# A change to a kernel

A Trainium2 kernel in raw Bass. Each change is traced through the code before it is run; then its result is given, and at the end why.

## The inputs

From the reference program:

~~~python
D_MODEL = 1024
BATCH = 1
SEQ = 128
DEPTH = 1
DEC_BATCH = 1
DEC_SEQ = 1024
PAST_LEN = 256
GRID_W = 64
MIX_WIDTH = D_MODEL
HG_WIDTH = MIX_WIDTH // 2
HG_HEAD_DIM = 128
HG_HEADS = HG_WIDTH // HG_HEAD_DIM
ATT_WIDTH = MIX_WIDTH - HG_WIDTH
HEAD_DIM = 64
N_HEADS = ATT_WIDTH // HEAD_DIM
N_KV_HEADS = 2
KV_WIDTH = N_KV_HEADS * HEAD_DIM
IN_WIDTH = 5 * HG_WIDTH + ATT_WIDTH + 2 * KV_WIDTH
D_FF = 128 * ((8 * D_MODEL // 3 + 127) // 128)
CHUNK = 16
Q_BLOCK = 128
ROPE_THETA = 10000.0
N_MOD = 9
ALPHA = (2.0 * DEPTH) ** 0.25
BETA = (8.0 * DEPTH) ** -0.25
LN_EPS = 1e-6
RMS_EPS = 1e-6
f32 = jnp.float32
kernel_name = "hymba_hgrn2_gqa_macaron_deepnorm_prefix_dit_step"
_drawn_inputs = setup_inputs
def setup_inputs(seed: int = 0) -> dict:
    key = jax.random.key(seed)
    ks = jax.random.split(key, 24)
    nrm = lambda k, shape, scale: scale * jax.random.normal(k, shape, f32)
    d = D_MODEL
    col_scale = jnp.ones((IN_WIDTH,), f32)
    col_scale = col_scale.at[HG_WIDTH:2 * HG_WIDTH].set(BETA).at[IN_WIDTH - KV_WIDTH:].set(BETA)
    return {
        "x_prompt": nrm(ks[0], (BATCH, SEQ, d), 1.0),
        "x_sample": nrm(ks[1], (DEC_BATCH, DEC_SEQ, d), 1.0),
        "cache_k": nrm(ks[2], (DEC_BATCH, DEPTH, PAST_LEN, N_KV_HEADS, HEAD_DIM), 1.0),
        "cache_v": nrm(ks[3], (DEC_BATCH, DEPTH, PAST_LEN, N_KV_HEADS, HEAD_DIM), 0.5),
        "state_hgrn_fwd": nrm(ks[4], (DEC_BATCH, DEPTH, HG_HEADS, HG_HEAD_DIM, HG_HEAD_DIM), 0.5),
        "state_hgrn_bwd": nrm(ks[5], (DEC_BATCH, DEPTH, HG_HEADS, HG_HEAD_DIM, HG_HEAD_DIM), 0.5),
        "c": nrm(ks[6], (DEC_BATCH, d), 1.0),
        "c_ctx": nrm(ks[7], (d,), 1.0),
        "w_mod": nrm(ks[8], (DEPTH, d, N_MOD * d), 0.5 * d ** -0.5),
        "b_mod": nrm(ks[9], (DEPTH, N_MOD * d), 0.02),
        "w_ffn1_in": nrm(ks[10], (DEPTH, d, 2 * D_FF), BETA * d ** -0.5),
        "w_ffn1_out": nrm(ks[11], (DEPTH, D_FF, d), BETA * D_FF ** -0.5),
        "w_ffn2_in": nrm(ks[12], (DEPTH, d, 2 * D_FF), BETA * d ** -0.5),
        "w_ffn2_out": nrm(ks[13], (DEPTH, D_FF, d), BETA * D_FF ** -0.5),
        "w_in": nrm(ks[14], (DEPTH, d, IN_WIDTH), d ** -0.5) * col_scale,
        "w_out": nrm(ks[15], (DEPTH, MIX_WIDTH, d), BETA * MIX_WIDTH ** -0.5),
        "q_norm_g": 1.0 + nrm(ks[16], (DEPTH, HEAD_DIM), 0.05),
        "k_norm_g": 1.0 + nrm(ks[17], (DEPTH, HEAD_DIM), 0.05),
        "hg_norm_g": 1.0 + nrm(ks[18], (DEPTH, HG_WIDTH), 0.05),
        "lb_logits_fwd": nrm(ks[19], (DEPTH + 1, HG_WIDTH), 0.5),
        "lb_logits_bwd": nrm(ks[20], (DEPTH + 1, HG_WIDTH), 0.5),
        "ln_g": 1.0 + nrm(ks[21], (DEPTH, 3, d), 0.05),
        "ln_b": nrm(ks[22], (DEPTH, 3, d), 0.02),
    }
def setup_inputs(seed=0):
    import zlib
    import numpy as np
    out = dict(_drawn_inputs(seed))
    spreads = {}
    factors = {'cache_k': 8.0,
     'cache_v': 8.0,
     'state_hgrn_fwd': 8.0,
     'state_hgrn_bwd': 8.0,
     'w_ffn1_in': 3.286,
     'w_ffn1_out': 3.288,
     'w_ffn2_in': 3.384,
     'w_ffn2_out': 3.376,
     'q_norm_g': 8.0,
     'hg_norm_g': 8.0}
    for name, (base, spread) in spreads.items():
        noise = np.random.default_rng([zlib.crc32(name.encode()), seed]).standard_normal(out[name].shape)
        drawn = base * np.exp(spread * noise) if base else spread * noise
        out[name] = __import__('jax').numpy.asarray(drawn.astype(out[name].dtype))
    for name, factor in factors.items():
        out[name] = (out[name] * factor).astype(out[name].dtype)
    return out
~~~

## The kernel

This version passes the check below. Parts that the changes do not touch are left out, as marked.

~~~python
from contextlib import ExitStack
import numpy as np
import concourse.bass as bass
from concourse import mybir
ALU = mybir.AluOpType
ACT = mybir.ActivationFunctionType
F32 = mybir.dt.float32
F16 = mybir.dt.float16
F32R = mybir.dt.float32r
I32 = mybir.dt.int32
AX_X = mybir.AxisListType.X
P = 128
D = 1024
KT = D // P
N_LAT, N_CTX = 1024, 128
TOK = N_LAT + N_CTX
NT = TOK // P
CTX_T = N_LAT // P
CH = 384
NCH = TOK // CH
# ... lines 21 to 23 left out
GB = 2
NG = NB // GB
HGW = 512
HGH = 4
NH, NKV, DH = 8, 2, 64
# ... lines 29 to 35 left out
EXPONENT = 0x7F800000
FULL = 2.0 ** -14
TINY = 1e-30
SCAN = 32
NSC = TOK // SCAN
LSC = N_LAT // SCAN
C_BMOD, C_LNG, C_LNB, C_C, C_CCTX, C_LBF, C_LBB, C_HGN, C_END = 0, 72, 96, 120, 128, 136, 144, 152, 156
# ... lines 43 to 49 stand in the diff
    def __call__(self, name, shape, dt=F32):
        size = int(np.prod(shape[1:])) * (2 if dt == F16 else 4)
        t = self.nc.alloc_sbuf_tensor_at(name, shape, dt, offset=self.at)
        self.at += (size + 31) // 32 * 32
        assert self.at <= self.nc.sbuf_usable_end, (name, self.at, self.nc.sbuf_usable_end)
        return t
class Chain:
    def __init__(self, eng, sem):
        self.eng, self.sem, self.n = eng, sem, 0
# ... lines 59 to 62 left out
class LoopChain(Chain):
    def begin(self, i, per, before=0):
# ... lines 65 to 69 left out
    def end(self):
# ... lines 71 to 77 left out
def largest(nc, out, x):
    return nc.vector.tensor_reduce(out, x, AX_X, ALU.max, apply_absolute_value=True)
class Feed:
    def __init__(self, K, ctx, nc, tag, src, tmp, banks, scale_i, shift_i, chunks=((0, 3), (3, 6), (6, 9))):
        self.K, self.nc, self.src, self.tmp, self.banks = K, nc, src, tmp, banks
        self.scale_i, self.shift_i, self.chunks = scale_i, shift_i, chunks
        sem = lambda n: K.semaphore(f"{tag}_{n}")
        self.turned, self.affine, self.hi, self.lo = sem("turned"), sem("affine"), sem("feed_hi"), sem("feed_lo")
# ... lines 86 to 98 left out
    def scale_pieces(self, act, c, *pieces):
        K, nc, nb = self.K, self.nc, len(self.banks)
        a0, wide = self.chunks[c][0] * P, (self.chunks[c][1] - self.chunks[c][0]) * P
        cuts = [(0, wide, 0)] if self.chunks[c][1] < NT else [(0, wide - P, 0), (wide - P, wide, 1)]
        for k in pieces:
# ... lines 104 to 107 left out
            for a, b, v in cuts:
                last = nc.scalar.activation(self.tmp[n % 2][:, a:b], self.banks[n % nb][:, a:b], ACT.Identity,
                                            bias=K.mod[:, self.shift_i * KT + k, v:v + 1],
                                            scale=K.mod[:, self.scale_i * KT + k, v:v + 1])
# ... lines 112 to 114 left out
    def scale(self, act, chunks=None):
# ... lines 116 to 118 left out
        K, nc = self.K, self.nc
# ... lines 120 to 127 left out
class Modulation:
# ... lines 129 to 132 left out
    def __init__(self, K, nc, place, banks):
        self.K, self.nc = K, nc
        sem = lambda n: K.semaphore(f"mod_{n}")
        self.rows1, self.rows2 = place("param_rows_1", [P, P]), place("param_rows_2", [C_END - P, P])
        self.silu = place("silu_cond", [P, KT, 2])
        self.pick = place("row_pick", [P, 2, 4, 4])
        self.row = place("gate_row", [4, 512])
        self.ncol = place("mod_scratch", [P, 16, 2])
        self.bounds = place("mod_bounds", [P, 8])
        self.ring_at = place.at
        self.ring = [place(f"w_mod_{i}", [P, 2, D]) for i in range(4)]
        self.acc = place("mod_sums", [P, 2, D])
        self.base = place("mod_row_base", [P, D])
        tmp = [place(f"mod_tmp_{i}", [P, CH]) for i in range(2)]
        self.feed = Feed(K, None, nc, "mod", K.Y, tmp, banks[4:7], 1, 0)
        self.p_col, self.p_mod, self.p_spread = banks[0], banks[1], banks[2]
        self.p_late, self.p_row, self.p_bound = banks[7][:, 3 * P:3 * P + 64], banks[6], banks[7][:, 3 * P:4 * P]
        self.rows_in, self.ident_ok, self.cols_t, self.cols_ok, self.silu_ok = (
            sem(n) for n in ("rows_in", "ident_ok", "cols_turned", "cols_ok", "silu_ok"))
        self.w_in = [sem(f"w_in_{i}") for i in range(4)]
        self.w_used, self.chain, self.mod_ok, self.x_in = (sem(n) for n in ("w_used", "chain", "mod_ok", "x_in"))
        self.bound_ok, self.bound_spread = sem("bounds_ready"), sem("bounds_spread")
        self.base_zero, self.base_in, self.picked, self.stepped = (
            sem(n) for n in ("row_base_zeroed", "row_base_loaded", "row_pick", "stepped"))
        self.summed, self.row_copied, self.row_out, self.late_read, self.late_ok = (
            sem(n) for n in ("summed", "row_copied", "rows_stored", "late_columns_read", "late_scaled"))
        self.w_mod = K.w_mod[0].rearrange("(k p) n -> p k n", p=P)
    def load_parameters(self, sp):
        K, rows1, rows2 = self.K, self.rows1, self.rows2
# ... lines 162 to 178 left out
    def load_late(self, sp, n):
        m, k = self.ORDER[n // 4], 2 * (n % 4)
        if n < 4:
            sp.wait_ge(self.w_used, n + 5)
        else:
            sp.wait_ge(self.stepped, 4 * (n - 3))
        sp.dma_start(self.ring[n % 4][:], self.w_mod[:, k:k + 2, m * D:(m + 1) * D]).then_inc(self.w_in[n % 4], 16)
# ... lines 186 to 199 left out
        nc, K = self.nc, self.K
        link = Chain(gp, self.picked)
# ... lines 202 to 211 left out
        nc, K = self.nc, self.K
# ... lines 213 to 253 left out
        K = self.K
# ... lines 255 to 267 left out
        nc, K = self.nc, self.K
        self.link = link = Chain(dve, self.chain)
# ... lines 270 to 278 left out
        nc, K, link, bounds = self.nc, self.K, self.link, self.bounds
# ... lines 280 to 314 left out
        nc, K, M, link, bounds, ncol = self.nc, self.K, self.K.mod, self.link, self.bounds, self.ncol
# ... lines 316 to 341 left out
        nc, K, link, bounds = self.nc, self.K, self.link, self.bounds
# ... lines 343 to 349 left out
class Projections:
    CHUNKS = ((0, 1), (1, 3), (3, 6), (6, 9))
    W, NP, NH10 = 256, 3, NH + NKV
    def __init__(self, K, nc, place, banks, ring_at, odd_at, out_at):
        self.K, self.nc = K, nc
        W, NP, NH10 = self.W, self.NP, self.NH10
        sem = lambda n: K.semaphore(f"qkv_{n}")
        fixed = lambda name, shape, at, dt=F32: nc.alloc_sbuf_tensor_at(name, shape, dt, offset=at)
        self.raw = [fixed(f"qkv_w_raw_{m}", [P, KT, W], ring_at + 8192 * m) for m in range(NP)]
# ... lines 359 to 361 left out
        self.part = [fixed(f"ffn1_gated_{i}", [P, D], out_at + 4096 * i) for i in range(2)]
# ... lines 363 to 366 left out
        self.gate = place("ffn1_gate_rows", [P, 2, D])
        self.rmax, self.wmax, self.wq, self.ws, self.winv = (
            place(f"qkv_w_{n}", [P, NP]) for n in ("row_max", "max", "unit", "scale", "inverse"))
        self.st, self.mv, self.rs = place("ffn1_stats", [P, 2, 6]), place("ffn1_meanvar", [P, NT, 2]), place("ffn1_rstd", [P, NT])
        self.ss, self.half = place("qkv_square_sums", [P, NT, NH10]), place("minus_half", [P, NH10])
        tmp = [fixed(f"qkv_feed_{i}", [P, CH], ring_at + 8192 + 1536 * i) for i in range(2)]
        self.feed = Feed(K, None, nc, "qkv", K.Y, tmp, banks[0:3], 4, 3, self.CHUNKS)
        self.banks, self.p_spread = [banks[3], banks[7]], banks[6]
        self.raw_in, self.w_max, self.w_spread, self.w_scale, self.w_hi, self.w_lo = (
            sem(n) for n in ("w_loaded", "w_max", "w_max_spread", "w_scaled", "w_hi", "w_lo"))
        self.gates, self.res, self.res_used = sem("gates_loaded"), [sem("residual_even"), sem("residual_odd")], sem("residual_used")
# ... lines 378 to 384 left out
        wv = self.K.w_mix[0].rearrange("(k p) n -> p k n", p=P)
# ... lines 386 to 400 left out
        K = self.K
# ... lines 402 to 419 left out
        nc, K, feed, W = self.nc, self.K, self.feed, self.W
# ... lines 421 to 478 left out
        nc, K, W, feed = self.nc, self.K, self.W, self.feed
# ... lines 480 to 522 left out
        nc, link = self.nc, self.link
# ... lines 524 to 533 left out
        self.link = Chain(dve, self.chain)
# ... lines 535 to 541 left out
    def vector(self, dve, py, hq, y_ready, y_added, done):
        nc, K, Y, feed, link, NH10 = self.nc, self.K, self.K.Y, self.feed, self.link, self.NH10
# ... lines 544 to 558 left out
        def unit(t):
            dve.wait_ge(self.bn, t + 1)
            dve.wait_ge(self.rstd, t + 1)
            nc.vector.tensor_scalar(Y[:, t, :], Y[:, t, :], self.mv[:, t, 0:1], self.rs[:, t:t + 1],
                                    ALU.subtract, ALU.mult).then_inc(self.z, 1)
# ... lines 564 to 566 left out
        def turned(t):
# ... lines 568 to 575 left out
            A, B = self.ra[:].rearrange("p (h d) -> p h d", d=DH), self.rb[:].rearrange("p (h c s e) -> p h c s e", h=NH10, c=2, s=2)
# ... lines 577 to 637 left out
    def pool(self, gp):
        nc = self.nc
        link = Chain(gp, self.pchain)
        link(nc.gpsimd.memset(self.half[:], -0.5))
        def norm_root(t):
            gp.wait_ge(self.bn, t + 1)
            link(nc.gpsimd.tensor_scalar(self.rs[:, t:t + 1], self.mv[:, t, 1:2], EPS, None, ALU.add))
            nc.gpsimd.tensor_tensor(self.rs[:, t:t + 1], self.rs[:, t:t + 1], self.half[:, 0:1], ALU.pow).then_inc(self.rstd, 1)
        def qk_root(t):
            gp.wait_ge(self.summed, t + 1)
            link(nc.gpsimd.tensor_scalar(self.ss[:, t, :], self.ss[:, t, :], 1.0 / DH, EPS, ALU.mult, ALU.add))
            nc.gpsimd.tensor_tensor(self.ss[:, t, :], self.ss[:, t, :], self.half[:], ALU.pow).then_inc(self.qk_rstd, 1)
# ... lines 650 to 654 left out
        norm_root(6)
        norm_root(7)
        norm_root(8)
# ... lines 658 to 683 stand in the diff
            sem(n) for n in ("w_hi", "w_lo", "o_hi", "o_lo", "y_ready", "y_taken"))
# ... lines 685 to 697 stand in the diff
        sp.dma_start(self.bB[:], K.ln_b[1:2, :].broadcast_to([P, D])).then_inc(self.affine_rows, 16)
    def load_residual(self, sp, t):
        if t >= 2:
            sp.wait_ge(self.res_used, t - 1)
        sp.dma_start(self.xs[t % 2][:], self.K.x1_rows(t)).then_inc(self.res[t % 2], 16)
# ... lines 703 to 721 stand in the diff
            for k in pieces:
# ... lines 723 to 731 stand in the diff
            unit(t, 1)
            if c == 0:
                win_spread(1)
            turn(c, 0, 1)
            unit(t + 1, 0)
# ... lines 737 to 742 left out
        pe.wait_ge(main.affine, 2 * KT)
# ... lines 744 to 746 left out
        self.feeds[1].turn_piece(pe, 0, k)
    def wait_columns(self, pe, c):
        pe.wait_ge(self.feeds[c // 2].lo, KT * (c % 2 + 1))
# ... lines 750 to 786 stand in the diff
        dve.wait_ge(self.rows, 64)
        dve.wait_ge(self.affine_rows, 32)
        for rows in (self.gR, self.bR, self.gB, self.bB):
            link(nc.vector.tensor_scalar(rows[:], rows[:], ALPHA, None, ALU.mult))
        dve.wait_ge(self.o_lo, KT)
    def residual(self, dve, t):
# ... lines 793 to 795 left out
        dve.wait_ge(self.res[t % 2], 16 * (t // 2 + 1))
        self.link(nc.vector.tensor_tensor(xs[:], xs[:], self.gR[:], ALU.mult))
        self.link(nc.vector.tensor_tensor(xs[:], xs[:], self.bR[:], ALU.add))
    def gated(self, dve, t, *halves):
        for half in halves:
            u, cols = 2 * t + half, slice(half * 512, (half + 1) * 512)
            dve.wait_ge(self.y_ready, u + 1)
            self.nc.vector.scalar_tensor_tensor(self.K.Y[:, t, cols], self.py[u % 3], self.oq[:], self.gate[:, int(t == CTX_T), cols],
                                                ALU.mult, ALU.mult).then_inc(self.y_taken, 1)
    def sums(self, dve, t):
        nc, Y = self.nc, self.K.Y
        dve.wait_ge(self.y_taken, 2 * t + 2)
        nc.vector.tensor_tensor(Y[:, t, :], Y[:, t, :], self.xs[t % 2][:], ALU.add).then_inc(self.res_used, 1)
# ... lines 809 to 811 left out
        for half in range(2):
            self.link(nc.vector.bn_stats(self.st[:, half, :], Y[:, t, half * 512:(half + 1) * 512]))
        nc.vector.bn_aggr(self.mv[:, t, :], self.st[:]).then_inc(self.bn, 1)
    def unit(self, dve, t):
        Y = self.K.Y
        dve.wait_ge(self.bn, t + 1)
        dve.wait_ge(self.rstd, t + 1)
        self.nc.vector.tensor_scalar(Y[:, t, :], Y[:, t, :], self.mv[:, t, 0:1], self.rs[:, t:t + 1],
                                     ALU.subtract, ALU.mult).then_inc(self.z, 1)
    def affine(self, dve, *tiles):
        Y = self.K.Y
        for t in tiles:
            dve.wait_ge(self.feeds[t // 6].turned, KT if t // TPC != 1 else 2 * KT)
            dve.wait_ge(self.z, t + 1)
            self.link(self.nc.vector.tensor_tensor(Y[:, t, :], Y[:, t, :], self.gB[:], ALU.mult))
            self.link(self.nc.vector.tensor_tensor(Y[:, t, :], Y[:, t, :], self.bB[:], ALU.add))
# ... lines 828 to 865 left out
    def pool(self, gp):
        nc, link = self.nc, Chain(gp, self.pchain)
        link(nc.gpsimd.memset(self.half[:], -0.5))
        for t in range(NT):
            gp.wait_ge(self.bn, t + 1)
            link(nc.gpsimd.tensor_scalar(self.rs[:, t:t + 1], self.mv[:, t, 1:2], EPS, None, ALU.add))
            nc.gpsimd.tensor_tensor(self.rs[:, t:t + 1], self.rs[:, t:t + 1], self.half[:], ALU.pow).then_inc(self.rstd, 1)
# ... lines 873 to 879 stand in the diff
        self.gB, self.bB = place(f"{tag}_ln_g_rows", [P, D]), place(f"{tag}_ln_b_rows", [P, D])
        self.st, self.mv, self.rs = place(f"{tag}_stats", [P, 2, 6]), place(f"{tag}_meanvar", [P, NT, 2]), place(f"{tag}_rstd", [P, NT])
        self.half = place(f"{tag}_minus_half", [P, 1])
        self.top, self.all, self.q, self.s = (place(f"{tag}_chunk_{n}", [P, NCH]) for n in ("top", "all_max", "unit", "scale"))
        self.fac, self.row = place(f"{tag}_chunk_factor", [P, NCH, GB]), place(f"{tag}_chunk_row_max", [P, GB])
        self.gates, self.rows, self.chain, self.pchain = (
            sem(n) for n in ("gates_loaded", "rows_loaded", "end_chain", "end_pool_chain"))
        self.bn, self.rstd, self.centred, self.row_done, self.stored = (
            sem(n) for n in ("bn_done", "rstd_done", "centred", "rows_done", "rows_stored"))
    def load_gates(self, sp):
        for v in range(2):
            sp.dma_start(self.gate[:, v, :], self.K.mod_rows[v:v + 1, self.gate_i * D:(self.gate_i + 1) * D]
                         .broadcast_to([P, D])).then_inc(self.gates, 16)
    def load_rows(self, sp):
        K = self.K
        sp.dma_start(self.gB[:], K.ln_g[self.ln_i:self.ln_i + 1, :].broadcast_to([P, D])).then_inc(self.rows, 16)
        sp.dma_start(self.bB[:], K.ln_b[self.ln_i:self.ln_i + 1, :].broadcast_to([P, D])).then_inc(self.rows, 16)
# ... lines 897 to 903 left out
        link = Chain(gp, self.pchain)
# ... lines 905 to 910 left out
        self.link = Chain(dve, self.chain)
        dve.wait_ge(self.rows, 32)
    def tile(self, dve, t, py, y_ready, y_added, done):
        nc, Y, link, c = self.nc, self.K.Y, self.link, t // TPC
        for half in range(2):
            m, cols = 2 * t + half, slice(half * 512, (half + 1) * 512)
# ... lines 917 to 921 left out
        for half in range(2):
# ... lines 923 to 932 left out
def ffn_phase(nc, K, place, banks, tag, w_in, w_out, unit_i, first=False, out_dst=None):
    with ExitStack() as ctx:
        sem = lambda n: K.semaphore(f"{tag}_{n}")
# ... lines 936 to 938 left out
        GV, wout_at = 1 if first else 2, place.at
# ... lines 940 to 943 left out
        odd_at = place.at - 4 * GB * TOK
        h = [place(f"{tag}_h_{x}", [P, GB, TOK], F16) for x in ("hi", "lo")]
        sa = [place(f"{tag}_silu_{i}", [P, CH]) for i in range(2)]
        rmax, wmax, wq, ws, winv = (place(f"{tag}_win_{n}", [P, 2]) for n in ("row_max", "max", "unit", "scale", "inverse"))
        omax, oq, os_ = (place(f"{tag}_wout_{n}", [P, GB]) for n in ("max", "unit", "scale"))
        hmax = place(f"{tag}_h_max", [P, GB, NCH])
        hrow = place(f"{tag}_h_row_max", [P, GB])
        htop, hall, hq, hs = (place(f"{tag}_h_{n}", [P, 1]) for n in ("top", "all_max", "unit", "scale"))
        hfac = place(f"{tag}_h_factor", [P, GB])
        mod = qkv = end = mix = None
        if first:
            mod = Modulation(K, nc, place, banks)
            place.at = max(place.at, mod.ring_at + 49152)
# ... lines 957 to 963 stand in the diff
        w_max, w_spread, w_scale, in_hi, in_lo = (sem(n) for n in ("win_max", "win_max_spread", "win_scaled", "win_hi", "win_lo"))
        out_in = [sem("wout_loaded_even"), sem("wout_loaded_odd")]
        o_scale, out_hi, out_lo = sem("wout_scaled"), sem("wout_hi"), sem("wout_lo")
        au, silu, hprod, h_hi, h_lo = sem("au_ready"), sem("silu_done"), sem("h_done"), sem("h_hi"), sem("h_lo")
        h_max, h_spread, h_scale = sem("h_max"), sem("h_max_spread"), sem("h_scaled")
        y_ready, y_added, chain = sem("y_ready"), sem("y_added"), sem("chain")
# ... lines 970 to 975 left out
        def _(sp):
            def load_in(blk, par):
                for s in range(2):
                    sp.dma_start(wraw[par][:, s], wi_v[:, s, :, bass.ds(blk * P, P)]).then_inc(raw_in[par], 16)
# ... lines 980 to 1021 left out
                mod.load_first(sp)
            else:
                mix.load(sp)
# ... lines 1025 to 1032 stand in the diff
                for b in range(GB):
                    load_out(b, b)
            sp.wait_ge(in_lo, 1)
            load_in(2, 0)
            if mix:
                for t in range(6, NT):
                    mix.load_residual(sp, t)
                sp.wait_ge(mix.y_ready, 2 * NT)
# ... lines 1041 to 1066 left out
        def _(pe):
# ... lines 1068 to 1164 left out
            def first_group(i):
# ... lines 1166 to 1187 left out
                if i == 9:
                    pe.wait_ge(y_added, (i - 1) * HPG + 3)
                    qkv.spread(pe)
                    bank_free = lambda: pe.wait_ge(qkv.w_scale, 1)
# ... lines 1192 to 1194 left out
            if mod:
                mod.first_products(pe, spread_first)
                mod.first_spread(pe)
                opening_group()
                for i in range(1, NG):
# ... lines 1200 to 1209 stand in the diff
                    group(i)
                last_group(NG - 1)
            if mod:
# ... lines 1213 to 1216 left out
        def _(act):
            def win_hi(blk, par):
                act.wait_ge(w_scale, blk + 1)
                nc.scalar.activation(win[par][0][:], wraw[par][:], ACT.Copy, scale=ws[:, par:par + 1]).then_inc(in_hi, 1)
            def wout_hi(i):
                act.wait_ge(o_scale, i + 1)
                for b in range(GB):
                    nc.scalar.activation(wout[0][:, b], oraw[b][:].unsqueeze(1) if mod else end.gated[:, b], ACT.Copy,
                                         scale=os_[:, b:b + 1]).then_inc(out_hi, 1)
            def hidden_hi(i, par):
                act.wait_ge(h_scale, i + 1)
                for c in range(NCH):
                    for b in range(GB):
                        nc.scalar.activation(h[0][:, b, c * CH:(c + 1) * CH], hf[par][:, b, c * CH:(c + 1) * CH], ACT.Copy,
                                             scale=hfac[:, b:b + 1]).then_inc(h_hi, 1)
            def gate(i, b, c, n=None):
                s = (b * NCH + c if n is None else n) % 2
                u = i * UPG + (b * NCH + c if n is None else n)
                act.wait_ge(au, u + 1)
                act.wait_ge(hprod, u + 1)
                nc.scalar.activation(sa[s][:], pa[s][:, 0:CH], ACT.Silu, scale=winv[:, b:b + 1]).then_inc(silu, 1)
# ... lines 1238 to 1253 left out
            def chunk_hi(c):
                act.wait_ge(h_scale, NG + c)
                for b in range(GB):
                    nc.scalar.activation(h[0][:, b, c * CH:(c + 1) * CH], hf[0][:, b, c * CH:(c + 1) * CH], ACT.Copy,
                                         scale=end.fac[:, c, b:b + 1]).then_inc(h_hi, 1)
# ... lines 1259 to 1291 left out
            else:
                main, late = mix.feeds
                mix.splits_hi(act)
                win_hi(0, 0)
                main.scale_pieces(act, 0, 0, 1, 2, 3)
                win_hi(1, 1)
                main.scale_pieces(act, 0, 4, 5, 6, 7)
                main.scale(act, (1,))
                gate(0, 0, 0, n=0)
# ... lines 1301 to 1310 stand in the diff
                    group(i, 0)
                    group(i + 1, 1)
                last_group(NG - 1)
# ... lines 1314 to 1317 left out
        def _(dve):
# ... lines 1319 to 1321 left out
            def win_max(blk, par, n):
                dve.wait_ge(raw_in[par], n * 32 + 32)
                largest(nc, rmax[:, par:par + 1], wraw[par][:].rearrange("p s k n -> p (s k n)")).then_inc(w_max, 1)
# ... lines 1325 to 1328 left out
            def win_scale(blk, par):
                win_power(blk, par)
                nc.vector.tensor_tensor(winv[:, par:par + 1], wq[:, par:par + 1], K.unit_a[:, unit_i:unit_i + 1],
                                        ALU.mult).then_inc(w_scale, 1)
# ... lines 1333 to 1337 left out
            def wout_scale(i):
                for b in range(GB):
                    dve.wait_ge(out_in[b], i * 16 + 16)
                    if mod:
                        link(largest(nc, omax[:, b:b + 1], oraw[b][:]))
                    else:
                        link(nc.vector.tensor_tensor(end.gated[:, b], oraw[b][:].unsqueeze(1).broadcast_to([P, 2, D]), end.gate[:], ALU.mult))
                        link(largest(nc, omax[:, b:b + 1], end.gated[:, b].rearrange("p v n -> p (v n)")))
                link(nc.vector.tensor_scalar(oq[:].bitcast(I32), omax[:].bitcast(I32), EXPONENT, None, ALU.bitwise_and))
                link(nc.vector.tensor_scalar(oq[:], oq[:], TINY, FULL, ALU.max, ALU.mult))
                nc.vector.reciprocal(os_[:], oq[:]).then_inc(o_scale, 1)
            def wout_lo(i):
                dve.wait_ge(o_scale, i + 1)
                for b in range(GB):
                    dve.wait_ge(out_hi, i * GB + (b + 1))
                    nc.vector.scalar_tensor_tensor(wout[1][:, b], oraw[b][:].unsqueeze(1) if mod else end.gated[:, b], os_[:, b:b + 1],
                                                   wout[0][:, b], ALU.mult, ALU.subtract).then_inc(out_lo, 1)
            def product(i, par, b, c, n=None):
                s = (b * NCH + c if n is None else n) % 2
                u = i * UPG + (b * NCH + c if n is None else n)
                dst = hf[par][:, b, c * CH:(c + 1) * CH]
                dve.wait_ge(silu, u + 1)
                nc.vector.scalar_tensor_tensor(dst, pu[s][:, 0:CH], winv[:, b:b + 1], sa[s][:],
                                               ALU.mult, ALU.mult).then_inc(hprod, 1)
                dve.wait_ge(hprod, u + 3)
                link(largest(nc, hmax[:, b, c:c + 1], dst))
# ... lines 1364 to 1375 left out
            def hidden_lo(i, par):
                for c in range(NCH):
                    for b in range(GB):
                        at = slice(c * CH, (c + 1) * CH)
# ... lines 1380 to 1542 left out
            else:
# ... lines 1544 to 1546 left out
                dve.wait_ge(end.gates, 32)
                mix.affine(dve, 1)
                product(0, 0, 0, 0, n=0)
                late.rest_pieces(dve, 0, 0, 1, 2, 3, 4, 5)
                product(0, 0, 1, 0, n=1)
                late.rest_pieces(dve, 0, 6, 7)
# ... lines 1553 to 1566 stand in the diff
                link.at = link.n
                per = 26
                link.begin(1, per, link.at - per)
                group(1, 1, 1, rows=True)
                link.end()
# ... lines 1572 to 1592 left out
def attention_phase(nc, K, place, banks):
    HPK = NH // NKV
    with ExitStack() as ctx:
        sem = lambda n: K.semaphore(f"att_{n}")
# ... lines 1597 to 1600 left out
        NU = NT * NKV
# ... lines 1602 to 1617 left out
        cache_in, q_twice, v_hi, v_lo, turned, hi, lo, rows = (
# ... lines 1619 to 1629 left out
        tiles = [len(keys(u)) for u in range(NU)]
# ... lines 1631 to 1639 left out
        split_at = {x: sum(y[0] != "r" for y in order[:i + 1]) for i, x in enumerate(order)}
# ... lines 1641 to 1965 left out
def hgrn_phase(nc, K, place, banks):
    with ExitStack() as ctx:
        sem = lambda n: K.semaphore(f"scan_{n}")
        raw, rmax = K.scan_raw, K.scan_rmax
        W = [[place(f"scan_w_{s}_{x}", [P, KT, P], F16) for x in ("hi", "lo")] for s in range(4)]
        wmax, wq = place("scan_w_max", [P, 5]), place("scan_w_unit", [P, 5])
        ws, winv = ([place(f"scan_w_{n}_{i}", [P, 5]) for i in range(2)] for n in ("scale", "inverse"))
# ... lines 1973 to 1977 left out
        B = [[place(f"scan_buf_{d}_{i}", [P, TOK]) for i in range(4)] for d in range(2)]
        nb = place("scan_norm", [P, TOK])
        S = place("states", [P, NSC, P])
# ... lines 1981 to 1992 left out
        (raw_in, w_hi, w_lo, acc_p, left, lbs, ready, head) = (
            sem(n) for n in ("w_loaded", "w_hi", "w_lo", "projected", "left_psum", "lb_ready", "consts_ready", "head_cols"))
        (logf, sums, sums_e, dev, e_dev, factors) = (
            sem(n) for n in ("logf", "sums", "sums_exp", "deviation", "deviation_exp", "factors"))
        (kt_s, kb_s, vb_s, a_s, am_s, u_s, st_s, o_s, oe_s) = (
# ... lines 1998 to 2003 stand in the diff
        V_, G_, F0, Q_, F1 = range(5)
        NBLK = 5
        COLS = SCAN_COLS
        COUNT = [NT, NCH, NCH, NCH, NCH]
# ... lines 2008 to 2018 left out
        ring_at = {x: i for i, x in enumerate(ring)}
        split_at = [(0, V_), (0, G_), (0, F0), (0, Q_), (0, F1), (1, V_), (1, F0), (1, Q_)]
        for n in range(1, HGH):
            split_at += [(n, G_), (n, F1)] + ([(n + 1, V_), (n + 1, F0), (n + 1, Q_)] if n + 1 < HGH else [])
        split_at = {x: i for i, x in enumerate(split_at)}
# ... lines 2024 to 2037 left out
        def _(sp):
# ... lines 2039 to 2045 left out
            def load(n, b):
                sp.wait_ge(w_lo, split_at[n - 1, b] + 1)
                sp.dma_start(raw[:, b], wv[:, :, COLS[b] + n * P:COLS[b] + (n + 1) * P]).then_inc(raw_in, 16)
            def spread_max(n, late):
                done = 2 * (n - 1) + late
                a, b = (4, 5) if late else (0, 4)
                sp.wait_ge(w_max, done + 1)
# ... lines 2053 to 2059 left out
            load(1, V_)
            load(1, G_)
            load(1, F0)
            load(1, Q_)
# ... lines 2064 to 2070 stand in the diff
                    load(h + 2, Q_)
                    load(h + 2, G_)
                    spread_max(h + 2, 0)
                    load(h + 2, F1)
# ... lines 2075 to 2080 left out
            sp.wait_ge(stored, HGH * 32 + 32)
        @block.gpsimd
        def _(gp):
# ... lines 2084 to 2101 left out
            for h in range(HGH):
# ... lines 2103 to 2105 left out
                for t0, t1 in ((0, 4), (4, NT)):
                    for c in range(CPT):
                        rows = slice(c * SCAN, (c + 1) * SCAN)
# ... lines 2109 to 2360 left out
        def _(dve):
# ... lines 2362 to 2397 left out
            def gates(h, d):
# ... lines 2399 to 2411 left out
                mid, end = (SCAN // 2 - 1, SCAN - 1) if d == 0 else (SCAN // 2, 0)
# ... lines 2413 to 2416 left out
            def products(h, d):
                if h >= HGH:
                    return
                Bk, Bq, Bi, Bd = B[d]
                dve.wait_ge(sums_e, h * 2 + d + 1)
                dve.wait_ge(e_dev, h * 2 + d + 1)
                dve.wait_ge(left, ring_at[h, Q_, NCH - 1] + 4)
                bc = lambda i: sc[d][:, i, :].unsqueeze(2).broadcast_to([P, NSC, SCAN])
                nc.vector.tensor_tensor(Bq[:], q[:], Bq[:], ALU.mult)
                link(nc.vector.tensor_tensor(Bd[:], Bk[:], Bd[:], ALU.mult))
                nc.vector.tensor_tensor(view_chunks(Bi), view_chunks(Bq), bc(0), ALU.mult)
                nc.vector.tensor_tensor(view_chunks(Bk), view_chunks(Bd), bc(2), ALU.mult).then_inc(factors, 1)
            def take_out(h, d, r):
                tiles = rounds[d][r]
# ... lines 2431 to 2460 left out
            def norm(h):
                if h < 0:
                    return
# ... lines 2464 to 2469 stand in the diff
                split(n, G_)
                dve.wait_ge(stored, h * 32 + 32)
                dve.wait_ge(init_in, h * 32 + 32)
                states(h, 0, 0, 0, 1)
                gates(h, 1)
                states(h, 0, 0, 2, 3)
                masked(h, 0, 1)
# ... lines 2477 to 2482 stand in the diff
                masked(h, 0, 2)
                take_out(h, 0, 1)
                states(h, 0, 2, 0)
                dve.sem_inc(fin_s, 1)
                last = row_max(n + 1, 0, G_, Q_)
                if last is not None:
# ... lines 2489 to 2511 stand in the diff
                if last is not None:
                    last.then_inc(w_max, 1)
                split(n + 1, Q_)
            dve.wait_ge(w_turned, 1)
            power(0, 0, NBLK, first_max.rearrange("p (j q) -> p j q", q=P))
# ... lines 2517 to 2523 left out
            row_max(1, 0, V_, G_, F0, Q_).then_inc(w_max, 1)
            split(0, F1)
            row_max(1, 1, F1).then_inc(w_max, 1)
# ... lines 2527 to 2535 left out
def rope_tables(np):
    half = DH // 2
# ... lines 2538 to 2553 left out
def program(nc, K):
    K.nc, K.held = nc, []
    place = Plan(nc, (nc.sbuf_base + 63) // 64 * 64)
    K.ident = place("ident", [P, P])
    K.mod = place("mod_cols", [P, 72, 2])
    K.cols = place("param_cols", [P, C_END])
    K.lbd = place("lb_logit_difference", [P, 2, HGH])
    K.unit_a = place("act_units", [P, 8])
    K.A = [place("act_hi", [P, KT, TOK], F16), place("act_lo", [P, KT, TOK], F16)]
    K.o_at = place.at
    K.Y = place("Y", [P, NT, D])
    phase = place.at
    mix = Plan(nc, K.o_at)
    K.O = mix("mix_out_T", [P, KT, TOK])
    mix_at = mix.at
    K.QK = mix("qk_rows", [P, NT, QW + KVW])
    K.V = mix("v_rows", [P, NT, KVW])
# ... lines 2571 to 2576 stand in the diff
        K.wide = [psum[:, 1024 * i:1024 * (i + 1)] for i in range(4)]
        banks = [psum[:, 512 * i:512 * (i + 1)] for i in range(8)]
        K.mod_rows = nc.dram_tensor("mod_rows", (2, N_MOD * D), F32).ap()
        K.spread = nc.dram_tensor("partition_maxima", (8, P), F32).ap()
        x1 = nc.dram_tensor("x_after_1", (TOK, D), F32).ap()
        K.x_rows = lambda t: K.x_sample[0, t * P:(t + 1) * P, :] if t < CTX_T else K.x_prompt[0]
        K.x1_rows = lambda t: x1[t * P:(t + 1) * P, :]
# ... lines 2584 to 2602 left out
    K, arrays = Kernel(), {}
    def declare(attr, array):
        arrays["in_" + attr] = np.ascontiguousarray(array)
        K.__dict__[attr] = nc.dram_tensor("in_" + attr, arrays["in_" + attr].shape, F32, kind="ExternalInput").ap()
# ... lines 2607 to 2610 left out
        K.__dict__[name] = nc.dram_tensor("out_" + name, shape, F32, kind="ExternalOutput").ap()
    K.ln_g, K.ln_b = K.ln_g[0], K.ln_b[0]
    K.cache_k, K.cache_v = K.cache_k[0, 0], K.cache_v[0, 0]
    K.state_f, K.state_b = K.state_f[0, 0], K.state_b[0, 0]
    K.new_f, K.new_b = K.new_f[0, 0], K.new_b[0, 0]
    K.new_k = K.new_k[0, 0].rearrange("t h d -> t (h d)")
    K.new_v = K.new_v[0, 0].rearrange("t h d -> t (h d)")
# ... lines 2618 to 2620 left out
~~~

## The check

Each version is built for the chip and then run in the instruction-level simulator with its race detector on. The run must end, and the outputs must be finite and agree with the reference within bounds. A version can fail by a data race, a semaphore race, a deadlock, NaN or inf, wrong values, a read of memory that it has not written, or a refusal by the build. The simulator fills memory that was never written with NaN and refuses most reads of bytes that still belong to an earlier tile.

## Change 1, to the kernel above

~~~diff
--- before.py
+++ after.py
@@ -43,7 +43,7 @@
 PASSES = ((0, 0), (0, 1), (1, 0))
 SCAN_RAW_AT = 208864
 SCAN_COLS = (HGW, 4 * HGW, 2 * HGW, 0, 3 * HGW)
-CHUNK_ORDER = ((0, 0), (1, 0), (0, 1), (1, 1), (0, 2), (1, 2))
+OPEN_ORDER = ((0, 0), (1, 0), (0, 1), (0, 2), (1, 1), (1, 2))
 class Plan:
     def __init__(self, nc, base):
         self.nc, self.at = nc, base
@@ -658,26 +658,26 @@
         for t in range(2, NT):
             qk_root(t)
 class MixOut:
-    def __init__(self, K, nc, place, banks, raw_at, w_at, row_at, feed_at):
+    def __init__(self, K, nc, place, banks, w_at, row_at, feed_at):
         self.K, self.nc = K, nc
         sem = lambda n: K.semaphore(f"mixout_{n}")
         fixed = lambda name, shape, at, dt=F32: nc.alloc_sbuf_tensor_at(f"mixout_{name}", shape, dt, offset=at)
-        self.raw = fixed("w_raw", [P, KT, D], raw_at)
+        self.raw, self.wmax, self.omax = K.mix_raw, K.mix_wmax, K.mix_omax
         self.w = [fixed(f"w_{x}", [P, KT, D], w_at + 16384 * i, F16) for i, x in enumerate(("hi", "lo"))]
         self.gR, self.bR = fixed("residual_ln_g", [P, D], row_at), fixed("residual_ln_b", [P, D], row_at + 4096)
         tmp = [fixed(f"feed_{i}", [P, CH], feed_at + 1536 * i) for i in range(4)]
+        self.wq, self.ws, self.otops, self.ofac = (place(f"mixout_{n}", [P, KT]) for n in ("w_unit", "w_scale", "o_weighted_max", "o_factor"))
+        self.otop, self.oall, self.oq, self.os = (place(f"mixout_o_{n}", [P, 1]) for n in ("top", "all_max", "unit", "scale"))
+        self.st, self.mv, self.rs = place("mixout_stats", [P, 2, 6]), place("mixout_meanvar", [P, NT, 2]), place("mixout_rstd", [P, NT])
+        self.half = place("mixout_minus_half", [P, 1])
         self.gate = place("mixout_gate_rows", [P, 2, D])
         self.gB, self.bB = place("mixout_ln_g_rows", [P, D]), place("mixout_ln_b_rows", [P, D])
         self.xs = [place(f"mixout_residual_{i}", [P, D]) for i in range(2)]
-        self.wmax, self.wq, self.ws, self.omax, self.ofac = (place(f"mixout_{n}", [P, KT]) for n in ("w_max", "w_unit", "w_scale", "o_max", "o_factor"))
-        self.otop, self.oall, self.oq, self.os = (place(f"mixout_o_{n}", [P, 1]) for n in ("top", "all_max", "unit", "scale"))
-        self.st, self.mv, self.rs = place("mixout_stats", [P, 2, 6]), place("mixout_meanvar", [P, NT, 2]), place("mixout_rstd", [P, NT])
-        self.half = place("mixout_minus_half", [P, 1])
         self.feeds = [Feed(K, None, nc, "mixout", K.Y, tmp[0:2], banks[0:4], 7, 6, ((0, 3), (3, 6))),
                       Feed(K, None, nc, "mixout_end", K.Y, tmp[2:4], banks[4:7], 7, 6, ((6, 9),))]
         self.py, self.o_spread_to = banks[4:7], banks[0][:, 0:P]
-        self.raw_in, self.rows, self.affine_rows, self.res, self.res_used = (
-            [sem(f"w_loaded_{i}") for i in range(4)], sem("rows_loaded"), sem("ln_rows_loaded"), [sem("residual_even"), sem("residual_odd")], sem("residual_used"))
+        self.rows, self.affine_rows, self.res, self.res_used = (
+            sem("rows_loaded"), sem("ln_rows_loaded"), [sem("residual_even"), sem("residual_odd")], sem("residual_used"))
         self.o_max, self.o_spread, self.o_scale, self.w_scale, self.chain, self.pchain = (
             sem(n) for n in ("o_max", "o_max_spread", "o_scaled", "w_scaled", "chain", "pool_chain"))
         self.w_hi, self.w_lo, self.o_hi, self.o_lo, self.y_ready, self.y_taken = (
@@ -685,13 +685,13 @@
         self.bn, self.rstd, self.z = sem("bn_done"), sem("rstd_done"), sem("z_done")
     def load(self, sp):
         K = self.K
-        wv = K.w_mix_out[0].rearrange("(k p) n -> p k n", p=P)
-        for k in range(0, KT, 2):
-            sp.dma_start(self.raw[:, k:k + 2, :], wv[:, k:k + 2, :]).then_inc(self.raw_in[k // 2], 16)
         for v in range(2):
             sp.dma_start(self.gate[:, v, :], K.mod_rows[v:v + 1, 5 * D:6 * D].broadcast_to([P, D])).then_inc(self.rows, 16)
         sp.dma_start(self.gR[:], K.ln_g[0:1, :].broadcast_to([P, D])).then_inc(self.rows, 16)
         sp.dma_start(self.bR[:], K.ln_b[0:1, :].broadcast_to([P, D])).then_inc(self.rows, 16)
+    def load_late(self, sp):
+        K = self.K
+        sp.wait_ge(self.w_lo, KT)
         for t in range(2):
             self.load_residual(sp, t)
         sp.dma_start(self.gB[:], K.ln_g[1:2, :].broadcast_to([P, D])).then_inc(self.affine_rows, 16)
@@ -703,19 +703,15 @@
     def tensor(self, pe, win_spread):
         nc, K = self.nc, self.K
         main = self.feeds[0]
+        def products(t, half, k):
+            for n, (a, w) in enumerate(PASSES):
+                last = nc.tensor.matmul(self.py[(2 * t + half) % 3], K.A[a][:, k, t * P:(t + 1) * P], self.w[w][:, k, half * 512:(half + 1) * 512],
+                                        start=(k == 0 and n == 0), stop=(k == KT - 1 and n == 2))
+            return last
         def unit(t, half):
-            u = 2 * t + half
-            if u >= 3:
-                pe.wait_ge(self.y_taken, u - 2)
-            n = 0
+            pe.wait_ge(self.y_taken, 2 * t + half - 2)
             for k in range(KT):
-                if u == 0:
-                    pe.wait_ge(self.w_lo, k + 1)
-                    pe.wait_ge(self.o_lo, k + 1)
-                for a, w in PASSES:
-                    last = nc.tensor.matmul(self.py[u % 3], K.A[a][:, k, t * P:(t + 1) * P], self.w[w][:, k, half * 512:(half + 1) * 512],
-                                            start=(n == 0), stop=(n == 3 * KT - 1))
-                    n += 1
+                last = products(t, half, k)
             last.then_inc(self.y_ready, 1)
         def turn(c, *pieces):
             pe.wait_ge(self.z, TPC * (c + 1))
@@ -723,9 +719,15 @@
                 main.turn_piece(pe, c, k)
         pe.wait_ge(self.o_max, 1)
         spread_max(nc, K, self.o_spread_to, self.otop[:]).then_inc(self.o_spread, 1)
-        for t in range(3):
-            unit(t, 0)
-            unit(t, 1)
+        for k in range(KT):
+            pe.wait_ge(self.w_lo, k + 1)
+            pe.wait_ge(self.o_lo, k + 1)
+            for t, half in ((0, 0), (0, 1), (1, 0)):
+                last = products(t, half, k)
+                if k == KT - 1:
+                    last.then_inc(self.y_ready, 1)
+        for t, half in ((1, 1), (2, 0), (2, 1)):
+            unit(t, half)
         win_spread(0)
         for c, t in ((0, 3), (1, 6)):
             unit(t, 0)
@@ -750,37 +752,33 @@
     def splits_hi(self, act):
         nc, K = self.nc, self.K
         act.wait_ge(self.w_scale, 1)
-        for k in range(KT):
-            nc.scalar.activation(self.w[0][:, k, :], self.raw[:, k, :], ACT.Copy, scale=self.ws[:, k:k + 1]).then_inc(self.w_hi, 1)
-        act.wait_ge(self.o_scale, 1)
-        for k in range(KT):
-            nc.scalar.activation(K.A[0][:, k, :], K.O[:, k, :], ACT.Copy, scale=self.ofac[:, k:k + 1]).then_inc(self.o_hi, 1)
+        for k in range(KT + 1):
+            if k < KT:
+                nc.scalar.activation(self.w[0][:, k, :], self.raw[k][:], ACT.Copy, scale=self.ws[:, k:k + 1]).then_inc(self.w_hi, 1)
+            if k == 1:
+                act.wait_ge(self.o_scale, 1)
+            if k:
+                nc.scalar.activation(K.A[0][:, k - 1, :], K.O[:, k - 1, :], ACT.Copy, scale=self.ofac[:, k - 1:k]).then_inc(self.o_hi, 1)
     def splits(self, dve):
         nc, K, link = self.nc, self.K, Chain(dve, self.chain)
         self.link = link
-        link(largest(nc, self.omax[:], K.O[:]))
-        for k in range(0, KT, 2):
-            dve.wait_ge(self.raw_in[k // 2], 16)
-            link(largest(nc, self.wmax[:, k:k + 2], self.raw[:, k:k + 2, :]))
-        link(nc.vector.tensor_scalar(self.wq[:].bitcast(I32), self.wmax[:].bitcast(I32), EXPONENT, None, ALU.bitwise_and))
+        link(nc.vector.tensor_scalar(self.wq[:].bitcast(I32), self.wmax.bitcast(I32), EXPONENT, None, ALU.bitwise_and))
         link(nc.vector.tensor_scalar(self.wq[:], self.wq[:], TINY, FULL, ALU.max, ALU.mult))
+        link(nc.vector.tensor_tensor(self.otops[:], self.omax, self.wq[:], ALU.mult))
+        nc.vector.tensor_reduce(self.otop[:], self.otops[:], AX_X, ALU.max).then_inc(self.o_max, 1)
         nc.vector.reciprocal(self.ws[:], self.wq[:]).then_inc(self.w_scale, 1)
-        link(nc.vector.tensor_tensor(self.omax[:], self.omax[:], self.wq[:], ALU.mult))
-        nc.vector.tensor_reduce(self.otop[:], self.omax[:], AX_X, ALU.max).then_inc(self.o_max, 1)
         def w_rest(k):
             dve.wait_ge(self.w_hi, k + 1)
-            nc.vector.scalar_tensor_tensor(self.w[1][:, k, :], self.raw[:, k, :], self.ws[:, k:k + 1], self.w[0][:, k, :],
+            nc.vector.scalar_tensor_tensor(self.w[1][:, k, :], self.raw[k][:], self.ws[:, k:k + 1], self.w[0][:, k, :],
                                            ALU.mult, ALU.subtract).then_inc(self.w_lo, 1)
-        for k in range(KT // 2):
-            w_rest(k)
         dve.wait_ge(self.o_spread, 1)
         link(nc.vector.tensor_reduce(self.oall[:], self.o_spread_to, AX_X, ALU.max))
         power_of_two(nc, link, self.oall[:], self.oq[:], self.os[:])
         nc.vector.tensor_scalar(self.ofac[:], self.wq[:], self.os[:], None, ALU.mult).then_inc(self.o_scale, 1)
-        for k in range(KT // 2, KT):
-            w_rest(k)
+        dve.wait_ge(self.w_scale, 1)
         dve.wait_ge(self.o_scale, 1)
         for k in range(KT):
+            w_rest(k)
             dve.wait_ge(self.o_hi, k + 1)
             nc.vector.scalar_tensor_tensor(K.A[1][:, k, :], K.O[:, k, :], self.ofac[:, k:k + 1], K.A[0][:, k, :],
                                            ALU.mult, ALU.subtract).then_inc(self.o_lo, 1)
@@ -873,7 +871,6 @@
 class Ending:
     def __init__(self, K, nc, tag, place, ln_i, gate_i, out_dst):
         self.K, self.nc, self.ln_i, self.gate_i, self.out_dst = K, nc, ln_i, gate_i, out_dst
-        self.at = place.at
         sem = lambda n: K.semaphore(f"{tag}_{n}")
         self.gate = place(f"{tag}_gate_rows", [P, 2, D])
         self.gated = place(f"{tag}_wout_gated", [P, GB, 2, D])
@@ -957,7 +954,7 @@
             qkv = Projections(K, nc, place, banks, mod.ring_at, odd_at, out_at)
         else:
             end = Ending(K, nc, tag, place, 2, 8, out_dst)
-            mix = MixOut(K, nc, place, banks, end.at, wout_at, odd_at, odd_at + 4 * GB * TOK)
+            mix = MixOut(K, nc, place, banks, wout_at, odd_at, odd_at + 4 * GB * TOK)
         pa, pu, py = banks[0:2], banks[2:4], banks[4:7]
         h_all, w_all = banks[7][:, 0:P], [banks[7][:, P:2 * P], banks[7][:, 2 * P:3 * P]]
         raw_in = [sem("win_loaded_even"), sem("win_loaded_odd")]
@@ -1025,8 +1022,8 @@
                 load_in(0, 0)
             load_in(1, 1)
             if mix:
-                sp.wait_ge(mix.w_lo, KT)
                 end.load_gates(sp)
+                mix.load_late(sp)
                 for t in range(2, 6):
                     mix.load_residual(sp, t)
             else:
@@ -1200,10 +1197,10 @@
                     first_group(i)
             else:
                 mix.tensor(pe, lambda blk: spread_win(1, 1) if blk else spread_first())
-                for n, (b, c) in enumerate(CHUNK_ORDER):
+                for n, (b, c) in enumerate(OPEN_ORDER):
                     mix.wait_columns(pe, c)
                     up(0, b, c, (lambda k: mix.turn_last(pe, k)) if n == 1 else None, n=n)
-                    if n == 4:
+                    if n == 3:
                         pe.wait_ge(w_scale, 2)
                         spread_win(2, 0)
                 with pe.Fori(1, NG - 1, 1) as i:
@@ -1301,10 +1298,10 @@
                 late.scale(act)
                 gate(0, 1, 0, n=1)
                 gate(0, 0, 1, n=2)
+                gate(0, 0, 2, n=3)
+                win_hi(2, 0)
+                gate(0, 1, 1, n=4)
                 wout_hi(0)
-                gate(0, 1, 1, n=3)
-                gate(0, 0, 2, n=4)
-                win_hi(2, 0)
                 gate(0, 1, 2, n=5)
                 group(1, 1)
                 with act.Fori(2, NG - 1, 2) as i:
@@ -1553,14 +1550,14 @@
                 win_max(2, 0, 1)
                 mix.affine(dve, 2)
                 product(0, 0, 0, 1, n=2)
-                wout_scale(0)
-                product(0, 0, 1, 1, n=3)
-                wout_lo(0)
-                mix.affine(dve, 3)
-                product(0, 0, 0, 2, n=4)
+                mix.affine(dve, 3, 4)
+                product(0, 0, 0, 2, n=3)
                 win_scale(2, 0)
                 win_lo(2, 0)
-                mix.affine(dve, 4, 5)
+                wout_scale(0)
+                product(0, 0, 1, 1, n=4)
+                wout_lo(0)
+                mix.affine(dve, 5)
                 product(0, 0, 1, 2, n=5)
                 hidden_max(0)
                 win_max(3, 1, 1)
@@ -1998,6 +1995,7 @@
             sem(n) for n in ("ke_turned", "ke_copied", "v_blocks", "weights", "weights_masked", "updates", "states", "out", "out_taken"))
         init_in, fin_s, sq_s, rs_s = (sem(n) for n in ("init_loaded", "final_ready", "squares", "rstd"))
         stored, chain, pchain = sem("states_stored"), sem("chain"), sem("pool_chain")
+        mix_in = [sem("mixout_w_loaded_first"), sem("mixout_w_loaded_last")]
         first_max, w_turned = K.wide[3][:, 0:5 * P], sem("first_w_max_spread")
         w_max, w_stored, w_spread, w_scale = sem("w_max"), sem("w_max_stored"), sem("w_max_loaded"), sem("w_scaled")
         wv = K.w_mix[0].rearrange("(k p) n -> p k n", p=P)
@@ -2064,7 +2062,17 @@
             spread_max(1, 0)
             load(1, F1)
             spread_max(1, 1)
+            def mix_weights(k, part):
+                sp.dma_start(K.mix_raw[k][:], K.w_mix_out[0][k * P:(k + 1) * P, :]).then_inc(mix_in[part], 16)
             for h in range(HGH):
+                if h == HGH - 2:
+                    for b in (V_, F0, Q_, G_, F1):
+                        sp.wait_ge(w_lo, split_at[HGH - 1, b] + 1)
+                        mix_weights(b, 0)
+                if h == HGH - 1:
+                    sp.wait_ge(acc_p, ring_at[HGH - 1, F1, NCH - 1] + 1)
+                    for k in range(NBLK, KT):
+                        mix_weights(k, 1)
                 if h + 2 < HGH:
                     load(h + 2, V_)
                     load(h + 2, F0)
@@ -2464,6 +2472,16 @@
                 dve.wait_ge(rs_s, h + 1)
                 link(nc.vector.scalar_tensor_tensor(acc[:], acc[:], K.cols[:, C_HGN + h:C_HGN + h + 1], nb[:], ALU.mult, ALU.mult))
                 link(nc.vector.tensor_tensor(K.O[:, h, :], acc[:], K.O[:, h, :], ALU.mult))
+                out_max(h)
+            def out_max(*tiles):
+                for k in tiles:
+                    largest(nc, K.mix_omax[:, k:k + 1], K.O[:, k, :])
+            def mix_weight_max(h, *tiles):
+                if h < HGH - 1:
+                    return
+                for k in tiles:
+                    dve.wait_ge(mix_in[k // NBLK], 16 * (KT - NBLK if k >= NBLK else NBLK))
+                    largest(nc, K.mix_wmax[:, k:k + 1], K.mix_raw[k][:])
             def scan_head(h):
                 n = h + 1
                 masked(h, 0, 0)
@@ -2477,6 +2495,7 @@
                 norm(h - 1)
                 take_out(h, 0, 0)
                 row_max(n + 1, 0, V_, F0)
+                mix_weight_max(h, 0, 1)
                 states(h, 0, 1, 0, 1)
                 products(h, 1)
                 states(h, 0, 1, 2, 3)
@@ -2489,23 +2508,30 @@
                     last.then_inc(w_max, 1)
                 take_out(h, 0, 2)
                 masked(h, 1, 0)
+                if h in (1, 2):
+                    out_max(2 * h + 2, 2 * h + 3)
+                mix_weight_max(h, 2, 3)
                 weight_scale(n, 1)
                 states(h, 1, 0, 0, 1)
                 split(n, F1)
+                mix_weight_max(h, 4)
                 states(h, 1, 0, 2, 3)
                 masked(h, 1, 1)
                 take_out(h, 1, 0)
                 columns(n)
                 weight_scale(n + 1, 0)
                 split(n + 1, V_)
+                mix_weight_max(h, 5)
                 states(h, 1, 1, 0, 1)
                 gates(n, 0)
+                mix_weight_max(h, 6)
                 states(h, 1, 1, 2, 3)
                 masked(h, 1, 2)
                 take_out(h, 1, 1)
                 states(h, 1, 2, 0)
                 dve.sem_inc(fin_s, 1)
                 products(n, 0)
+                mix_weight_max(h, 7)
                 split(n + 1, F0)
                 take_out(h, 1, 2)
                 last = row_max(n + 1, 1, F1)
@@ -2571,6 +2597,9 @@
     att_at = mix.at
     K.scan_raw = nc.alloc_sbuf_tensor_at("scan_w_raw", [P, 5, KT, P], F32, offset=SCAN_RAW_AT)
     K.scan_rmax = K.unit_a[:, 3:8]
+    K.mix_raw = [nc.alloc_sbuf_tensor_at(f"mixout_w_raw_{k}", [P, D], F32, offset=SCAN_RAW_AT + 4096 * k if k < 5 else mix_at + 4096 * (k - 5))
+                 for k in range(KT)]
+    K.mix_omax, K.mix_wmax = K.cols[:, C_BMOD:C_BMOD + KT], K.cols[:, C_BMOD + KT:C_BMOD + 2 * KT]
     with ExitStack() as ctx:
         psum = ctx.enter_context(nc.psum_tensor("psum", [P, 4096], F32))
         K.score_banks = psum[:, 0:2560]
~~~

### Trace

1. Hunks in order.
- Constant: `CHUNK_ORDER` becomes `OPEN_ORDER`, with (0,2) before (1,1).
- `MixOut.__init__`: raw weights and maxima come from `K`; small tiles are placed first; `otops` is new; `raw_in` goes.
- `load` loses the weight DMAs; `load_late` waits `w_lo`, then loads residuals 0, 1 and `gB`, `bB`.
- `tensor`: the first three output units interleave over k in banks 4, 5, 6.
- `splits_hi`/`splits`: weight and activation pieces alternate.
- `Ending`: `self.at` goes.
- SP of the second FFN: `end.load_gates` no longer waits.
- PE/ACT/DVE opening order changes, and `wout_*` moves later.
- Scan phase: `mix_in` semaphores, eight weight DMAs, `out_max`, `mix_weight_max`.
- `program`: `K.mix_raw[0..4]` on `SCAN_RAW_AT`, 5..7 on `mix_at`; maxima in `K.cols[:, 0:16]`.

2. Are slots 0..4 free when the DMA writes them? `K.scan_raw` is [P,5,8,128] F32, so slot b is 4096 bytes, equal to one `mix_raw`. SP waits `w_lo >= split_at[3,b]+1`. The printed list orders head 3 as V, F0, Q (n=2 pass), then G, F1, the same order as the loop. The low split follows the high split and the row maximum, so the slot is dead. Closed.

3. Can SP stall DVE at h=2? SP stops there until `split(3,F1)`, inside `scan_head(2)`, after DVE's waits `stored >= 96` and `init_in >= 96`. At h=1 the kept line `load(3,F1)` already waits for `split(2,F1)`, inside `scan_head(1)` after `stored >= 64` and `init_in >= 64`. The dependency has the same shape one head later, provided the unprinted loop tail is uniform in h. At h=2 the old loads and `spread_max` are absent. No cycle shows.

4. At h=3 SP waits `acc_p` for the last F1 chunk, then writes 12288 bytes at `mix_at`. Each W pair (hi, lo) is 2*2048 = 4096 bytes, so three pairs fit that range if the scan plan starts there. PE completes matmuls in program order, so the last projection frees W if F1 ends the ring. `products` waits `left >= ring_at[h,Q_,NCH-1] + 4`, which leaves open whether F1 follows Q. DVE asks for `mix_in[1]` only after `gates(3,1)` and `products(3,1)`, so the projection is not held back by that wait.

5. `mix_in`: five DMAs give 80 on the first semaphore, three give 48 on the second. DVE waits 80 for k<5 and 48 for k>=5, both full totals. The Trainium skill's DMA page warns that partial counts prove nothing; none is used. Closed.

6. Maxima. `norm(h)` links the write of `K.O[:,h,:]` before `out_max(h)`. Tiles 4..7 are taken at h=1 (4,5) and h=2 (6,7); they are attention output, from the earlier phase. The last reduce, column 3, carries no increment. Its reader is `tensor_tensor(otops, omax, wq)`, and two linked DVE instructions complete before that. VectorE's queue is strict FIFO, and the kernel uses such covering elsewhere (`Bq` before the linked `Bd` in `products`). The `mix_wmax` writes have linked work behind them. `K.cols[:, 0:16]` is inside b_mod (0..72), whose job ends in the first FFN; C_HGN at 152 is untouched.

7. Space in the second FFN, relative to the base. Fixed: 512+576+640+32+32+36864+36864 = 75520. `K.O` and `Y` are both 36864, so `mix_at` equals this phase start. FFN buffers before `h`: wraw 16384, win 16384, wout 16384, oraw 8192, hf 18432, reaching 151296 (sizes inferred from use). `h` 9216, `sa` 3072 and small tiles 480 reach 164064. End: 8192+16384+8192+448 reach 197280. Mix small tiles 512 reach 197792; `gate` reaches 205984; `gB`, `bB` 214176; `xs` 222368. The total grows by 32 bytes over the old one. The early-loaded `gate` stays 2880 bytes below 208864, less the base, which is not printed. `gB`, `bB` and `xs` do cross the raw weights.

8. Is that crossing ordered? `load_late` does `sp.wait_ge(self.w_lo, KT)`. `w_lo` = 8 follows every DVE read in `w_rest`, and each waited `w_hi`, covering ACT's reads. Closed. `end.gate` at 164064..172256 touches no raw weight now, so its lost wait is harmless.

9. `mix_raw[5..7]` occupy phase start to +12288. Which FFN buffer lies there? `mixout_w` at `wout_at` takes 32768 bytes, so `wraw` and `win` are before it. If `win` is first, its writer `win_hi(0,0)` follows `splits_hi` on ACT and needs a win scale from the spread that PE does after six mix units, hence after `w_lo` = 8. If `wraw` were first, the unguarded `load_in(0, 0)` and `load_in(1, 1)` would overwrite them. Lines 936 to 938 are left out; this stays open.

10. `splits`: DVE scales, sends `o_max`, then `w_scale`. ACT makes w_hi 0 and w_hi 1, waits `o_scale`, then o_hi 0. DVE reaches `o_scale` through PE's spread before any `w_rest`. Trip 0: w_hi 1, then o_hi 1. Trip 4: w_hi 5, o_hi 5. Trip 7: w_hi 8, o_hi 8. ACT never waits on the low parts. No cycle.

11. PE: units 0,1,2 use `py[0..2]`, three banks. Each starts at k=0,n=0 and stops at k=7,n=2. The PSUM page's zero region is one bank, so interleaving clears nothing of a neighbour. `y_ready` rises 1,2,3 in order. Unit 3 waits `y_taken >= 1`; the last, 17, waits 15. `rows` still totals 64, `affine_rows` 32.

12. Opening order: ACT, PE and DVE all run (0,0),(1,0),(0,1),(0,2),(1,1),(1,2). `win_hi(2,0)` overwrites `win[0]`; its last reader is now n=3, and `gate(…n=3)` waited `au` for it. `winv[0]` is rewritten after product 3, whose wait on `silu` covers ACT's read. PE spreads block 2 at n=3, after DVE's `win_max(2,0,1)`. For c=2, `late.rest_pieces` reaches 7 before product 2. `wout_scale(0)` precedes product 4 and `wout_hi(0)` follows gate 4, while `wout_lo(0)` follows product 4: consistent. `affine(3,4)` asks for 2*KT turned, already reached.

13. Weighing: no printed line breaks. The riskiest access is the DMA into `mix_raw[5..7]`: its first half is held by `sp.wait_ge(acc_p, ...)`, its second half rests on unprinted placement. If that is wrong, a data race with `load_in(0, 0)` comes first. The careful reordering of `gate`, `gB`, `xs` around the other raw block fits a layout that was counted out. The forecast is a pass.

Verdict before the run: it passes the check (chance of passing: 70 in 100).

### Result

The version passed the check. It also gave the right result on a Trainium2 chip.

## Why change 1 passed

A near version failed with a data race:

~~~text
RaceCondition: Single-core race (core 0)
READ(mixout_w_raw_3_64) without proper synchronization with prior op WRITE(mixout_minus_half_18636) which is Pool instruction #155, but this READ is only synchronized with Pool instructions through #154.
Prior Instruction I-22631 :  PL Memset out=[dt.float32@mixout_minus_half_18636_set:[[1, 128], [1, 1]]] mode=Const constant=3204448256  update:S[mixout_pool_chain]++1
[cut]
~~~

From that version to this one:

~~~diff
--- before.py
+++ after.py
@@ -667,11 +667,11 @@
         self.gR, self.bR = fixed("residual_ln_g", [P, D], row_at), fixed("residual_ln_b", [P, D], row_at + 4096)
         tmp = [fixed(f"feed_{i}", [P, CH], feed_at + 1536 * i) for i in range(4)]
-        self.gate = place("mixout_gate_rows", [P, 2, D])
-        self.gB, self.bB = place("mixout_ln_g_rows", [P, D]), place("mixout_ln_b_rows", [P, D])
-        self.xs = [place(f"mixout_residual_{i}", [P, D]) for i in range(2)]
         self.wq, self.ws, self.otops, self.ofac = (place(f"mixout_{n}", [P, KT]) for n in ("w_unit", "w_scale", "o_weighted_max", "o_factor"))
         self.otop, self.oall, self.oq, self.os = (place(f"mixout_o_{n}", [P, 1]) for n in ("top", "all_max", "unit", "scale"))
         self.st, self.mv, self.rs = place("mixout_stats", [P, 2, 6]), place("mixout_meanvar", [P, NT, 2]), place("mixout_rstd", [P, NT])
         self.half = place("mixout_minus_half", [P, 1])
+        self.gate = place("mixout_gate_rows", [P, 2, D])
+        self.gB, self.bB = place("mixout_ln_g_rows", [P, D]), place("mixout_ln_b_rows", [P, D])
+        self.xs = [place(f"mixout_residual_{i}", [P, D]) for i in range(2)]
         self.feeds = [Feed(K, None, nc, "mixout", K.Y, tmp[0:2], banks[0:4], 7, 6, ((0, 3), (3, 6))),
                       Feed(K, None, nc, "mixout_end", K.Y, tmp[2:4], banks[4:7], 7, 6, ((6, 9),))]
~~~

The easiest place to break is the second FFN's own tiles falling on weights loaded during the scan. `K.mix_raw[3]` covers bytes 221152 to 225248 and stays live until `w_rest(3)`. Pool opens its program with `link(nc.gpsimd.memset(self.half[:], -0.5))`, behind no wait.

In the near version `gate`, `gB`, `bB` and `xs` came before the small tiles, so `half` started 222336 bytes above the unprinted plan base. For a small base that lies inside `mix_raw[3]`. The message names this pair: the Pool Memset into `mixout_minus_half_18636` (#155) against a READ of `mixout_w_raw_3_64`, ordered with Pool only through #154. The cut text does not name the reader; it is likely the ACT copy or `w_rest`. An unordered memset can destroy one float32 weight in each partition.

In this version the small tiles come first, so `half` ends at base + 197792, below `SCAN_RAW_AT` = 208864. `gate`, loaded early, ends at base + 205984, also below if the base is under 2880. Only `gB`, `bB` and `xs` cross the raw block. Their first DMAs are in `load_late`, behind `sp.wait_ge(self.w_lo, KT)`. That count follows every `w_rest`, each of which waited for ACT's `w_hi`. The deciding rule, that an unguarded write must not share bytes with a live read, comes from the code's offsets and the message.

The trace in hindsight. The forecast was right. Steps 7 and 8 decided it: the byte layout and `load_late`'s wait. They closed `gate`, `gB`, `bB` and `xs`, but never named Pool's unguarded memset of `half`, the access the near version lost to, though the layout put it below the raw block.

Step 7 is false in "The total grows by 32 bytes": the old code placed five `[P, KT]` tiles, the new one four, so it shrinks by 32.

Step 3 assumed a uniform loop tail, step 4 the scan plan's start and the ring's end, step 7 some inferred sizes and a small base, and step 9 left the tile at `mix_at` open. The result settles steps 3, 4 and 9 in the simulator: no deadlock and no race on `mix_raw[5]` to `mix_raw[7]`.

To carry over. When a buffer at a fixed offset is made live across a phase boundary, add up the next phase's tiles in bytes and list each one that crosses it, including small constants. For each, find the wait before its first write, a memset at the head of an engine's program being the likely one without any.
